# Finer-grained dependencies on the normalised activations in the input projection, interleaving of the first tile's norm with its matmuls, and earlier halo matmuls in the FFN up-projection

A Trainium2 kernel in raw Bass for eight cores, reviewed for correctness before it was run.

## The reference

~~~python
import math
import jax, jax.numpy as jnp
from jax import lax
import numpy as np
D_MODEL = 4096
BATCH = 4
SEQ = 4096
DEPTH = 1
DEC_BATCH = 8
DEC_SEQ = 2048
PAST_LEN = 128
DA_HEADS = 8
DA_HEAD_DIM = 128
DA_QK = DA_HEADS * 2 * DA_HEAD_DIM
DA_V = DA_HEADS * 2 * DA_HEAD_DIM
GLA_HEADS = 4
GLA_DK = 256
GLA_DV = 512
GLA_K = GLA_HEADS * GLA_DK
GLA_V = GLA_HEADS * GLA_DV
GLA_GATE_RANK = 16
GLA_GATE_TAU = 16.0
GLA_CHUNK = 64
D_FF = 11008
CONV_WIDTH = 3
REL_BUCKETS = 32
REL_MAX_DIST = 128
Q_BLOCK = 128
EPS = 1e-6
D_IN = DA_QK + DA_QK + DA_V + GLA_K + GLA_K + GLA_V + GLA_V + 2 * GLA_GATE_RANK + 2 * D_MODEL
kernel_name = 'hybrid_diffattn_gla_convffn_encoder'
def _rmsnorm(x, g):
    xf = x.astype(jnp.float32)
    y = xf * lax.rsqrt(jnp.mean(xf * xf, axis=-1, keepdims=True) + EPS)
    return (y * g.astype(jnp.float32)).astype(x.dtype)
def _t5_bucket(rel):
    half = REL_BUCKETS // 2
    max_exact = half // 2
    ret = jnp.where(rel > 0, half, 0)
    n = jnp.abs(rel)
    nf = jnp.maximum(n, 1).astype(jnp.float32)
    large = max_exact + (jnp.log(nf / max_exact) / math.log(REL_MAX_DIST / max_exact)
                         * (half - max_exact)).astype(jnp.int32)
    large = jnp.minimum(large, half - 1)
    return ret + jnp.where(n < max_exact, n, large)
def _diff_attention(q, k, v, rel_bias, lam):
    B, H, _, T, d = q.shape
    nq = T // Q_BLOCK
    qb = q.reshape(B, H, 2, nq, Q_BLOCK, d).transpose(3, 0, 1, 2, 4, 5)
    kpos = jnp.arange(T, dtype=jnp.int32)
    def block(args):
        i, qi = args
        qpos = i * Q_BLOCK + jnp.arange(Q_BLOCK, dtype=jnp.int32)
        bias = rel_bias[_t5_bucket(kpos[None, :] - qpos[:, None])]
        bias = jnp.transpose(bias, (2, 0, 1)).astype(jnp.float32)
        s = jnp.einsum('bhmqd,bhmkd->bhmqk', qi, k).astype(jnp.float32) + bias[None, :, None]
        p = jax.nn.softmax(s, axis=-1)
        w = p[:, :, 0] - lam * p[:, :, 1]
        return jnp.einsum('bhqk,bhkv->bhqv', w.astype(v.dtype), v)
    o = lax.map(block, (jnp.arange(nq, dtype=jnp.int32), qb))
    return o.transpose(1, 0, 3, 2, 4).reshape(B, T, H, 2 * d)
def _gla_chunked(q, k, v, log_a):
    B, H, T, dk = q.shape
    dv = v.shape[-1]
    C = GLA_CHUNK
    N = T // C
    q, k, log_a = (t.reshape(B, H, N, C, dk) for t in (q, k, log_a))
    v = v.reshape(B, H, N, C, dv)
    b = jnp.cumsum(log_a, axis=3)
    b_last = b[:, :, :, -1:, :]
    q_dec = q * jnp.exp(b)
    k_inv = k * jnp.exp(-b)
    mask = jnp.tril(jnp.ones((C, C), dtype=bool))
    att = jnp.where(mask, jnp.einsum('bhncd,bhnsd->bhncs', q_dec, k_inv), 0.0)
    o_intra = jnp.einsum('bhncs,bhnsv->bhncv', att, v)
    k_dec = k * jnp.exp(b_last - b)
    decay = jnp.exp(b_last[:, :, :, 0, :])
    def step(S, xs):
        qd, kd, vn, dn = xs
        o = jnp.einsum('bhcd,bhdv->bhcv', qd, S)
        S = dn[..., None] * S + jnp.einsum('bhcd,bhcv->bhdv', kd, vn)
        return S, o
    xs = tuple(jnp.moveaxis(t, 2, 0) for t in (q_dec, k_dec, v, decay))
    S0 = jnp.zeros((B, H, dk, dv), jnp.float32)
    _, o_inter = lax.scan(step, S0, xs)
    o = o_intra + jnp.moveaxis(o_inter, 0, 2)
    return o.reshape(B, H, T, dv)
def _depthwise_conv3(a, w, bias):
    ap = jnp.pad(a, ((0, 0), (1, 1), (0, 0)))
    return ap[:, :-2] * w[0] + ap[:, 1:-1] * w[1] + ap[:, 2:] * w[2] + bias
def _encoder_layer(x, lambda_init, rel_bias, g_mix, w_in, q_norm_g, k_norm_g, lambda_q1, lambda_k1,
                   lambda_q2, lambda_k2, da_subln_g, w_gate_fwd, b_gate_fwd, w_gate_bwd, b_gate_bwd,
                   gla_norm_g, w_branch_a, w_branch_b, w_out, g_ffn, w_up, conv_w, conv_b, w_down):
    B, T, _ = x.shape
    f32 = jnp.float32
    h = _rmsnorm(x, g_mix)
    z = h @ w_in
    widths = [DA_QK, DA_QK, DA_V, GLA_K, GLA_K, GLA_V, GLA_V, GLA_GATE_RANK, GLA_GATE_RANK, D_MODEL, D_MODEL]
    points = [int(c) for c in np.cumsum(widths)[:-1]]
    (da_q, da_k, da_v, gl_q, gl_k, gl_v, gl_r, gl_lf, gl_lb, gate_a, gate_b) = jnp.split(z, points, axis=-1)
    q = _rmsnorm(da_q.reshape(B, T, DA_HEADS, 2, DA_HEAD_DIM), q_norm_g) * (DA_HEAD_DIM ** -0.5)
    k = _rmsnorm(da_k.reshape(B, T, DA_HEADS, 2, DA_HEAD_DIM), k_norm_g)
    q = q.transpose(0, 2, 3, 1, 4)
    k = k.transpose(0, 2, 3, 1, 4)
    v = da_v.reshape(B, T, DA_HEADS, 2 * DA_HEAD_DIM).transpose(0, 2, 1, 3)
    lam = (jnp.exp(jnp.sum(lambda_q1.astype(f32) * lambda_k1.astype(f32)))
           - jnp.exp(jnp.sum(lambda_q2.astype(f32) * lambda_k2.astype(f32))) + lambda_init)
    o_a = _diff_attention(q, k, v, rel_bias, lam)
    o_a = (_rmsnorm(o_a, da_subln_g) * (1.0 - lambda_init)).reshape(B, T, DA_V)
    def heads(t, dh):
        return t.reshape(B, T, GLA_HEADS, dh).transpose(0, 2, 1, 3).astype(f32)
    gq = heads(gl_q, GLA_DK) * (GLA_DK ** -0.5)
    gk = heads(gl_k, GLA_DK)
    gv = heads(gl_v, GLA_DV)
    la_f = heads(jax.nn.log_sigmoid((gl_lf @ w_gate_fwd + b_gate_fwd).astype(f32)) / GLA_GATE_TAU, GLA_DK)
    la_b = heads(jax.nn.log_sigmoid((gl_lb @ w_gate_bwd + b_gate_bwd).astype(f32)) / GLA_GATE_TAU, GLA_DK)
    flip = lambda t: jnp.flip(t, axis=2)
    o_b = _gla_chunked(gq, gk, gv, la_f) + flip(_gla_chunked(flip(gq), flip(gk), flip(gv), flip(la_b)))
    o_b = _rmsnorm(o_b.transpose(0, 2, 1, 3), gla_norm_g).astype(x.dtype)
    o_b = (o_b * jax.nn.silu(gl_r.reshape(B, T, GLA_HEADS, GLA_DV))).reshape(B, T, GLA_V)
    merged = jax.nn.sigmoid(gate_a) * (o_a @ w_branch_a) + jax.nn.sigmoid(gate_b) * (o_b @ w_branch_b)
    x = x + merged @ w_out
    h2 = _rmsnorm(x, g_ffn)
    a, g = jnp.split(h2 @ w_up, 2, axis=-1)
    a = _depthwise_conv3(a, conv_w, conv_b)
    return x + (jax.nn.gelu(a) * g) @ w_down
def setup_inputs(seed: int = 0) -> dict:
    key = jax.random.key(seed)
    ks = jax.random.split(key, 25)
    f32 = jnp.float32
    L = DEPTH
    def nrm(k, shape, scale):
        return jax.random.normal(k, shape, f32) * scale
    def gain(k, shape):
        return 1.0 + 0.02 * jax.random.normal(k, shape, f32)
    return {
        'x_prompt': nrm(ks[0], (BATCH, SEQ, D_MODEL), 1.0),
        'x_sample': nrm(ks[1], (DEC_BATCH, DEC_SEQ, D_MODEL), 1.0),
        'rel_bias': nrm(ks[2], (REL_BUCKETS, DA_HEADS), 0.5),
        'g_mix': gain(ks[3], (L, D_MODEL)),
        'w_in': nrm(ks[4], (L, D_MODEL, D_IN), D_MODEL ** -0.5),
        'q_norm_g': gain(ks[5], (L, DA_HEAD_DIM)),
        'k_norm_g': gain(ks[6], (L, DA_HEAD_DIM)),
        'lambda_q1': nrm(ks[7], (L, DA_HEAD_DIM), 0.1),
        'lambda_k1': nrm(ks[8], (L, DA_HEAD_DIM), 0.1),
        'lambda_q2': nrm(ks[9], (L, DA_HEAD_DIM), 0.1),
        'lambda_k2': nrm(ks[10], (L, DA_HEAD_DIM), 0.1),
        'da_subln_g': gain(ks[11], (L, 2 * DA_HEAD_DIM)),
        'w_gate_fwd': nrm(ks[12], (L, GLA_GATE_RANK, GLA_K), GLA_GATE_RANK ** -0.5),
        'b_gate_fwd': nrm(ks[13], (L, GLA_K), 0.1),
        'w_gate_bwd': nrm(ks[14], (L, GLA_GATE_RANK, GLA_K), GLA_GATE_RANK ** -0.5),
        'b_gate_bwd': nrm(ks[15], (L, GLA_K), 0.1),
        'gla_norm_g': gain(ks[16], (L, GLA_DV)),
        'w_branch_a': nrm(ks[17], (L, DA_V, D_MODEL), DA_V ** -0.5),
        'w_branch_b': nrm(ks[18], (L, GLA_V, D_MODEL), GLA_V ** -0.5),
        'w_out': nrm(ks[19], (L, D_MODEL, D_MODEL), D_MODEL ** -0.5),
        'g_ffn': gain(ks[20], (L, D_MODEL)),
        'w_up': nrm(ks[21], (L, D_MODEL, 2 * D_FF), D_MODEL ** -0.5),
        'conv_w': nrm(ks[22], (L, CONV_WIDTH, D_FF), CONV_WIDTH ** -0.5),
        'conv_b': nrm(ks[23], (L, D_FF), 0.02),
        'w_down': nrm(ks[24], (L, D_FF, D_MODEL), D_FF ** -0.5),
    }
def reference(x_prompt, x_sample, rel_bias, g_mix, w_in, q_norm_g, k_norm_g, lambda_q1, lambda_k1,
              lambda_q2, lambda_k2, da_subln_g, w_gate_fwd, b_gate_fwd, w_gate_bwd, b_gate_bwd,
              gla_norm_g, w_branch_a, w_branch_b, w_out, g_ffn, w_up, conv_w, conv_b, w_down):
    y_prompt = x_prompt
    y_sample = x_sample
    for l in range(DEPTH):
        lambda_init = 0.8 - 0.6 * math.exp(-0.3 * l)
        lp = (g_mix[l], w_in[l], q_norm_g[l], k_norm_g[l], lambda_q1[l], lambda_k1[l], lambda_q2[l],
              lambda_k2[l], da_subln_g[l], w_gate_fwd[l], b_gate_fwd[l], w_gate_bwd[l], b_gate_bwd[l],
              gla_norm_g[l], w_branch_a[l], w_branch_b[l], w_out[l], g_ffn[l], w_up[l], conv_w[l],
              conv_b[l], w_down[l])
        y_prompt = _encoder_layer(y_prompt, lambda_init, rel_bias, *lp)
        y_sample = _encoder_layer(y_sample, lambda_init, rel_bias, *lp)
    return (y_prompt, y_sample)
~~~

## The kernel before

This version passed the check below.

Parts that the change does not touch are left out, as marked.

~~~python
import math
from contextlib import ExitStack
import numpy as np
import concourse.bass as bass
import concourse.mybir as mybir
from concourse.bass_utils import run_bass_kernel_spmd
F32 = mybir.dt.float32
BF16 = mybir.dt.bfloat16
AF = mybir.ActivationFunctionType
ALU = mybir.AluOpType
EPS = 1e-6
NEG = -30000.0
SHIFT = -8.0
class Dep:
    __slots__ = ("w", "r")
    def __init__(self):
        self.w = []
        self.r = []
class Op:
    __slots__ = ("eng", "fn", "deps", "signal", "isdma", "sigidx", "slot", "target")
class Prog:
    ENG = ("pe", "act", "dve", "pool", "sp")
# ... lines 23 to 87 left out
    def emit(self):
# ... lines 89 to 105 left out
        with ExitStack() as st:
            esem = {e: st.enter_context(nc.semaphore("s_" + e)) for e in self.ENG}
            dsem = {}
            for e in self.ENG:
                for s in range(min(self.K, dcount[e])):
                    dsem[(e, s)] = st.enter_context(nc.semaphore("d_%s%d" % (e, s)))
# ... lines 112 to 189 left out
def in_groups(cfg):
    HA, HG, D = cfg["HA"], cfg["HG"], cfg["D"]
    QK, GK_, GV_ = HA * 256, HG * 256, HG * 512
# ... lines 193 to 200 left out
def build(cfg, dbg=()):
    D, NT, HA, HG, DFF = cfg["D"], cfg["NT"], cfg["HA"], cfg["HG"], cfg["DFF"]
    KC = D // 128
    NB = NT // 128
    TT = 512
    NTT = NT // TT
    NQC = NT // 512
    NKT = NT // 128
    QK, GKW, GVW = HA * 256, HG * 256, HG * 512
    KCB = QK // 128
    KCG = GVW // 128
    FT = DFF // 128
    groups, DIN = in_groups(cfg)
    nc = bass.Bass("TRN2", target_bir_lowering=False)
    def din(name, shape):
        return nc.dram_tensor(name, list(shape), F32, kind="ExternalInput").ap()
    def dscr(name, shape, dt=BF16):
        kind = "ExternalOutput" if name in dbg else "Internal"
        return nc.dram_tensor(name, list(shape), dt, kind=kind).ap()
    x_in = din("x", (NT, D))
    y_out = nc.dram_tensor("y", [NT, D], F32, kind="ExternalOutput").ap()
# ... lines 222 to 248 left out
    WB = {}
# ... lines 250 to 257 left out
    QT = dscr("s_qt", (2 * HA, 128, NT))
    KT = dscr("s_kt", (2 * HA, 128, NT))
    VV = dscr("s_v", (NT, QK))
    GQT = dscr("s_gqt", (2 * HG, 128, NT))
    GKT = dscr("s_gkt", (2 * HG, 128, NT))
    GKM = dscr("s_gk", (NT, GKW))
    GVM = dscr("s_gv", (NT, GVW))
    GRM = dscr("s_gr", (NT, GVW))
    GLT = dscr("s_glt", (32, NT), F32)
    SGA = dscr("s_sga", (KC, 128, NT))
    SGB = dscr("s_sgb", (KC, 128, NT))
    OAT = dscr("s_oat", (KCB, 128, NT))
    OBT = dscr("s_obt", (KCG, 128, NT))
    OFW = dscr("s_of", (NT, GVW), F32)
    HT = dscr("s_ht", (NT // 512, 128, KC, 512))
    X1 = dscr("s_x1", (NT, D), F32)
    UBI = dscr("s_ubias", (8, 1152), F32)
    P = Prog(nc)
    es = ExitStack()
    SB_BYTES = 207 * 1024
    BIG = es.enter_context(nc.sbuf_tensor("big", [128, SB_BYTES // 2], BF16))
# ... lines 279 to 294 left out
    ps_t = es.enter_context(nc.psum_tensor("ps", [128, 4096], F32))
    ps_all = ps_t[:]
    banks = [ps_t[:, i * 512:(i + 1) * 512] for i in range(8)]
    PS = Ring(list(banks))
# ... lines 299 to 319 left out
    UE = 2048
# ... lines 321 to 328 left out
    WBD = {}
# ... lines 330 to 360 left out
    def emit_unit(u, engs):
# ... lines 362 to 367 left out
        if eng == "act":
            P.op("act", lambda e, o=a16[:, 0:n * CW], i=a32[:, 0:n * CW]: e.copy(out=o, in_=i), r=[d32], w=[d16, d4])
        else:
            P.op(eng, lambda e, o=a16[:, 0:n * CW], i=a32[:, 0:n * CW]: e.tensor_copy(out=o, in_=i), r=[d32], w=[d16, d4])
        P.dma("pool", dstap, a16[:, 0:n * CW].rearrange("p (k c) -> p k c", c=CW), r=[d16], w=[dep])
    def pump_win(upto, engs=("dve", "act")):
        while pump_state["win"] < min(upto, len(win_units)):
            for u in win_units[pump_state["win"]]:
                emit_unit(u, engs)
# ... lines 377 to 389 left out
    def norm_transpose_block(loader, g_rep, gT, xt_ring, xn_ring, ss_ring, hT, hT_dep, col0, width=128):
# ... lines 391 to 404 left out
        G = min(4, KC)
        for kg in range(KC // G):
            pa, pd = PS.next()
            pb = pa.bitcast(BF16)
            for i in range(G):
                kc = kg * G + i
                P.op("pe", lambda e, o=pb[:, i * 128:i * 128 + width], i_=na[0:width, kc * 128:(kc + 1) * 128]:
                     e.transpose(out=o, in_=i_, identity=ident_b[0:width, 0:width]), r=[nd], w=[pd])
            if g_rep is not None:
                src = pb[:, 0:G * 128].rearrange("p (g t) -> p g t", t=128)[:, :, 0:width]
                dst = hT[:, kg * G:(kg + 1) * G, col0:col0 + width]
                if kg % 2 == 0:
                    P.op("act", lambda e, o=dst, i_=src: e.copy(out=o, in_=i_), r=[pd], w=[hT_dep])
                else:
                    P.op("dve", lambda e, o=dst, i_=src: e.tensor_copy(out=o, in_=i_), r=[pd], w=[hT_dep])
            else:
                for i in range(G):
                    kc = kg * G + i
                    src = pb[:, i * 128:i * 128 + width]
                    dst = hT[:, kc, col0:col0 + width]
                    if i % 2 == 0:
                        P.op("act", lambda e, o=dst, i_=src, kc=kc: e.activation(out=o, in_=i_, func=AF.Copy,
                                                                                 scale=gT[:, kc:kc + 1]),
                             r=[pd], w=[hT_dep])
                    else:
                        P.op("dve", lambda e, o=dst, i_=src, kc=kc: e.tensor_scalar(out=o, in0=i_, scalar1=gT[:, kc:kc + 1],
                                                                                    scalar2=None, op0=ALU.mult),
                             r=[pd], w=[hT_dep])
    def mm_group(out_ps, pd, lhs_list, rhs_list, r):
        n = len(lhs_list)
        for i in range(n):
            P.op("pe", lambda e, l=lhs_list[i], rr=rhs_list[i], s=(i == 0), t=(i == n - 1):
                 e.matmul(out_ps, lhsT=l, rhs=rr, start=s, stop=t), r=r, w=[pd])
    bump[0] = base_mark
    if True:
        psb = sb
        TA = 2 * TT
        NTA = NT // TA
        a_xt, xtd = psb("a_xt", (128, D)), Dep()
        a_xst = a_xt.bitcast(BF16)[:, 0:D].rearrange("p (k t) -> p k t", t=128)
        a_xn, xnd = psb("a_xn", (128, D), BF16), Dep()
        ss_ring = Ring([psb("a_ss%d" % i, (128, 1)) for i in range(2)])
        a_gT = psb("a_gT", (128, KC))
        hT = [psb("a_hT%d" % i, (128, KC, TT), BF16) for i in range(2)]
        hT_dep = [Dep(), Dep()]
        wt_ring = Ring([psb("a_wt%d" % i, (128, KC, 512), BF16) for i in range(2)])
        wt_slices = [[Dep() for _ in range(KC)] for _ in range(2)]
        sq_ring = Ring([psb("a_sq%d" % i, (128, 512), BF16) for i in range(2)])
        rb_ring = Ring([psb("a_rb%d" % i, (128, 512)) for i in range(2)])
        st_ring = Ring([psb("a_st%d" % i, (128, 512), BF16) for i in range(5)])
        st32_ring = Ring([psb("a_st32%d" % i, (32, 512)) for i in range(2)])
        gdep = Dep()
        a_grow = a_xt[0:KC, 0:128]
        P.dma("sp", a_grow, g_mix.rearrange("o (c p) -> (o c) p", p=128), w=[gdep])
        pa, pd = PS.next()
        P.op("pe", lambda e, pa=pa: e.transpose(out=pa[:, 0:KC], in_=a_grow, identity=ident_f[0:KC, 0:KC]), r=[gdep], w=[pd])
        P.op("dve", lambda e, pa=pa: e.tensor_copy(out=a_gT, in_=pa[:, 0:KC]), r=[pd], w=[gdep])
        P.barrier()
        sdep = Dep()
        ht_dep = [Dep() for _ in range(NB)]
        flat = [(ta, name, cg, CW, kind) for ta in range(NTA) for (name, c0, n, CW, kind) in groups
                for cg in range(n // CW)]
        n_it = len(flat) // NTA
        wts = {}
        def norm_in(blk):
            r0 = blk * 128
            sa, sd = ss_ring.next()
            P.dma("sp", a_xt, x_in[r0:r0 + 128, :], w=[xtd])
            P.op("act", lambda e, sa=sa: e.activation(out=a_xn, in_=a_xt, func=AF.Square, accum_out=sa), r=[xtd], w=[sd, xnd])
            rstd_from_ss(sa, D, sd)
            P.op("dve", lambda e, sa=sa: e.tensor_scalar(out=a_xn, in0=a_xt, scalar1=sa[:, 0:1], scalar2=None, op0=ALU.mult),
                 r=[xtd, sd], w=[xnd])
        def norm_out(dst, dstd, c0):
            for kg in range(KC // min(4, KC)):
                norm_group(dst, dstd, c0, kg)
        def norm_group(dst, dstd, c0, kg):
            G = min(4, KC)
            pa, pd = PS.next()
            pb = pa.bitcast(BF16)
            for i in range(G):
                kc = kg * G + i
                P.op("pe", lambda e, o=pb[:, i * 128:(i + 1) * 128], i_=a_xn[:, kc * 128:(kc + 1) * 128]:
                     e.transpose(out=o, in_=i_, identity=ident_b), r=[xnd], w=[pd])
            src = pb[:, 0:G * 128].rearrange("p (g t) -> p g t", t=128)
            o = dst[:, kg * G:(kg + 1) * G, c0:c0 + 128]
            if kg % 2 == 0:
                P.op("act", lambda e, o=o, i_=src: e.copy(out=o, in_=i_), r=[pd], w=[dstd])
            else:
                P.op("dve", lambda e, o=o, i_=src: e.tensor_copy(out=o, in_=i_), r=[pd], w=[dstd])
        def cast_unit(u, wa, sl, k0):
            src, dstap, n, CW, dep = u
            a32, d32 = p0_t0.next()
            v32 = a32[:, 0:n * CW].rearrange("p (k c) -> p k c", c=CW)
            P.dma("sp", v32, src, w=[d32])
            eng = ("dve", "act")[pump_state["i"] % 2]
            pump_state["i"] += 1
            for k in range(n):
                o, i_, g = wa[:, k0 + k, 0:CW], v32[:, k, :], a_gT[:, k0 + k:k0 + k + 1]
                if eng == "act":
                    P.op("act", lambda e, o=o, i_=i_, g=g: e.activation(out=o, in_=i_, func=AF.Copy, scale=g),
                         r=[d32], w=[sl[k0 + k]])
                else:
                    P.op("dve", lambda e, o=o, i_=i_, g=g: e.tensor_scalar(out=o, in0=i_, scalar1=g, scalar2=None,
                                                                          op0=ALU.mult), r=[d32], w=[sl[k0 + k]])
            P.dma("pool", dstap, wa[:, k0:k0 + n, 0:CW], r=sl[k0:k0 + n], w=[dep])
        def begin_w(idx):
            ta, name, cg, CW, kind = flat[idx]
            wa, _ = wt_ring.next()
            sl = wt_slices[idx % 2]
            wts[idx] = (wa, sl)
            if ta > 0:
                P.dma("sp", wa[:, :, 0:CW], WB[name][cg], r=[WBD[(name, cg)]], w=sl)
                return []
            todo, k0 = [], 0
            for u in win_units[idx]:
                todo.append((cast_unit, u, wa, sl, k0))
                k0 += u[2]
            return todo
        def mm_sl(out_ps, pd, lhs_list, rhs_list, hd, sl):
            n = len(lhs_list)
            for i in range(n):
                P.op("pe", lambda e, l=lhs_list[i], rr=rhs_list[i], s=(i == 0), t=(i == n - 1):
                     e.matmul(out_ps, lhsT=l, rhs=rr, start=s, stop=t), r=[hd, sl[i]], w=[pd])
        def qk_tail(name, ct, t0, pa, pd, qa, qd):
            p2, p2d = PS.next()
            P.op("pe", lambda e: e.matmul(p2, lhsT=ones_b, rhs=qa, start=True, stop=True), r=[qd], w=[p2d])
            ra, rd = rb_ring.next()
            P.op("act", lambda e: e.activation(out=ra, in_=p2, func=AF.Ln, bias=eps_col, scale=1.0 / 128), r=[p2d], w=[rd])
            P.op("act", lambda e: e.activation(out=ra, in_=ra, func=AF.Exp, scale=-0.5), r=[rd], w=[rd])
            sa, sd = st_ring.next()
            gcol = gq_col[:, 0:1] if name == "q" else gq_col[:, 1:2]
            P.op("dve", lambda e: e.scalar_tensor_tensor(out=sa, in0=pa, scalar=gcol, in1=ra, op0=ALU.mult, op1=ALU.mult),
                 r=[pd, rd], w=[sd])
            P.dma("pool", (QT if name == "q" else KT)[ct, :, t0:t0 + TT], sa, r=[sd], w=[sdep])
        def gk_tail(ct, t0, sa, sd):
            p2, p2d = PS.next()
            pb = p2.bitcast(BF16)
            for b in range(TT // 128):
# ... lines 543 to 545 left out
            P.op("dve", lambda e: e.tensor_copy(out=s2, in_=pb[:, 0:512]), r=[p2d], w=[s2d])
            P.dma("pool", GKM[t0:t0 + TT, ct * 128:(ct + 1) * 128].rearrange("(b p) c -> p b c", p=128),
                  s2.rearrange("p (b c) -> p b c", c=128), r=[s2d], w=[sdep])
        tails = []
        def flush_tails(keep=0):
            while len(tails) > keep:
                f, a = tails.pop(0)
                f(*a)
        def one_group(idx, half, jb):
            ta, name, cg, CW, kind = flat[idx]
            wa, sl = wts[idx]
            wv = wa[:, :, 0:CW]
            t0 = ta * TA + half * TT
            h_, hd = hT[half], hT_dep[half]
            pa, pd = PS.next()
            if kind.startswith("tm"):
                b = jb
                mm_sl(pa[:, 0:CW], pd, [h_[:, kc, b * 128:(b + 1) * 128] for kc in range(KC)],
                      [wv[:, kc, :] for kc in range(KC)], hd, sl)
                flush_tails()
                sa, sd = st_ring.next()
# ... lines 567 to 573 left out
            M = min(128, CW)
            ct = cg * max(1, CW // 128) + jb
            mm_sl(pa[0:M, :], pd, [wv[:, kc, jb * 128:jb * 128 + M] for kc in range(KC)],
                  [h_[:, kc, :] for kc in range(KC)], hd, sl)
            flush_tails()
            if kind == "fm_qk":
                qa, qd = sq_ring.next()
                P.op("act", lambda e: e.activation(out=qa, in_=pa, func=AF.Square), r=[pd], w=[qd])
                tails.append((qk_tail, (name, ct, t0, pa, pd, qa, qd)))
            elif kind == "fm_plain":
                sa, sd = st_ring.next()
                sc = 256.0 ** -0.5 if name == "gq" else 1.0
                P.op("act", lambda e: e.activation(out=sa, in_=pa, func=AF.Copy, scale=sc), r=[pd], w=[sd])
                P.dma("pool", (GQT if name == "gq" else GKT)[ct, :, t0:t0 + TT], sa, r=[sd], w=[sdep])
                if name == "gk":
                    tails.append((gk_tail, (ct, t0, sa, sd)))
            elif kind == "fm_sig":
                sa, sd = st_ring.next()
                P.op("act", lambda e: e.activation(out=sa, in_=pa, func=AF.Sigmoid), r=[pd], w=[sd])
                P.dma("pool", (SGA if name == "ga" else SGB)[ct, :, t0:t0 + TT], sa, r=[sd], w=[sdep])
            elif kind == "fm_glr":
                sa, sd = st32_ring.next()
                P.op("dve", lambda e: e.tensor_copy(out=sa, in_=pa[0:32, :]), r=[pd], w=[sd])
                P.dma("pool", GLT[:, t0:t0 + TT], sa, r=[sd], w=[sdep])
        rp = {"ld": 0, "q": []}
        def rest_load():
            src, dstap, n, CW, dep = rest_units[rp["ld"]]
            a32, d32 = p0_s32.next()
            P.dma("sp", a32[:, 0:n * CW].rearrange("p (k c) -> p k c", c=CW), src, w=[d32])
            rp["q"].append((rest_units[rp["ld"]], a32, d32))
            rp["ld"] += 1
        def rest_cast():
            (src, dstap, n, CW, dep), a32, d32 = rp["q"].pop(0)
            a16, d16 = p0_s16.next()
            P.op("dve", lambda e: e.tensor_copy(out=a16[:, 0:n * CW], in_=a32[:, 0:n * CW]), r=[d32], w=[d16, d4])
            P.dma("pool", dstap, a16[:, 0:n * CW].rearrange("p (k c) -> p k c", c=CW), r=[d16], w=[dep])
            pump_state["rest"] += 1
        def rest_step():
            more = rp["ld"] < len(rest_units)
            if rp["q"] and (len(rp["q"]) >= 3 or not more):
                rest_cast()
            if more:
                rest_load()
        def norm_jobs(ta):
            out = []
            for blk in range(ta * 8, ta * 8 + 8):
                sq = {}
                def load(blk=blk):
                    P.dma("sp", a_xt, x_in[blk * 128:(blk + 1) * 128, :], w=[xtd])
                def stat(sq=sq):
                    sq["s"] = ss_ring.next()
                    sa, sd = sq["s"]
                    P.op("act", lambda e: e.activation(out=a_xn, in_=a_xt, func=AF.Square, accum_out=sa), r=[xtd],
                         w=[sd, xnd])
                    rstd_from_ss(sa, D, sd)
                def scale(sq=sq):
                    sa, sd = sq["s"]
                    P.op("dve", lambda e: e.tensor_scalar(out=a_xn, in0=a_xt, scalar1=sa[:, 0:1], scalar2=None,
                                                          op0=ALU.mult), r=[xtd, sd], w=[xnd])
                def store(blk=blk):
                    P.dma("pool", HT[blk // 4, :, :, (blk % 4) * 128:(blk % 4 + 1) * 128], a_xst, r=[xtd], w=[ht_dep[blk]])
                out += [load, stat, scale]
                out += [lambda kg=kg: norm_group(a_xst, xtd, 0, kg) for kg in range(KC // min(4, KC))]
                out += [store]
            return out
        for f, *a in begin_w(0):
            f(*a)
        for blk in range(8):
            norm_in(blk)
            norm_out(hT[blk // 4], hT_dep[blk // 4], (blk % 4) * 128)
        slots_tile = sum((n // CW) * 2 * (TT // 128 if kind.startswith("tm") else max(1, CW // 128))
                         for (name, c0, n, CW, kind) in groups)
        acc = {"r": 0, "n": 0}
        njobs, n_all = [], 0
        for idx in range(len(flat)):
            ta, name, cg, CW, kind = flat[idx]
            it = idx % n_it
            if it == 0:
                njobs = norm_jobs(ta + 1) if ta + 1 < NTA else []
                n_all = len(njobs)
                acc["n"] = 0
            units = begin_w(idx + 1) if idx + 1 < len(flat) else []
            n_j = TT // 128 if kind.startswith("tm") else max(1, CW // 128)
            per = -(-len(units) // (2 * n_j))
            for half in range(2):
                for jb in range(n_j):
                    for _ in range(per):
                        if units:
                            f, *a = units.pop(0)
                            f(*a)
                    one_group(idx, half, jb)
                    if ta > 0:
                        acc["r"] += len(rest_units) + 4
                        while acc["r"] >= slots_tile * (NTA - 1):
                            acc["r"] -= slots_tile * (NTA - 1)
                            rest_step()
                    acc["n"] += n_all
                    while acc["n"] >= slots_tile - 8 * n_j and njobs:
                        acc["n"] -= slots_tile - 8 * n_j
                        njobs.pop(0)()
                if it == n_it - 1:
                    if ta + 1 < NTA:
                        while njobs:
                            njobs.pop(0)()
                        flush_tails()
                        bl = (ta + 1) * 8 + half * 4
                        P.dma("sp", hT[half], HT[bl // 4], r=ht_dep[bl:bl + 4], w=[hT_dep[half]])
            wts.pop(idx)
        while rp["q"] or rp["ld"] < len(rest_units):
            rest_step()
        flush_tails()
        P.barrier()
    if "stopA" in dbg:
        P.finish()
        P.emit()
        es.close()
        return nc
    bump[0] = base_mark
    if True:
        NG = NT // 1024
        NSL = 2 * NG
        WB_ = 704
        PS_S = Ring([ps_all[:, 0:1024], ps_all[:, 1024:2048]])
        PS_T = Ring(list(banks[4:6]))
        PS_O = Ring(list(banks[6:8]))
# ... lines 699 to 715 left out
        p_aps = [sb("b_p%d" % i, (128, 2, NT), BF16) for i in range(3)]
        p_deps = [[[Dep() for _ in range(NG)] for _ in range(2)] for _ in range(3)]
        wt_ring = Ring([sb("b_wt%d" % i, (128, 1024), BF16) for i in range(4)])
        z_ring = Ring([sb("b_z%d" % i, (128, 2, NG)) for i in range(4)])
# ... lines 720 to 726 left out
        jk_ring = Ring([sb("b_junk%d" % i, (128, 256), BF16) for i in range(2)])
        sd0 = Dep()
        P.dma("sp", lamv, lam_in, w=[sd0])
        P.dma("sp", gsub, da_subln_g.partition_broadcast(128)[:, 0, :], w=[sd0])
# ... lines 731 to 745 left out
        pa, pd = PS_T.next()
        P.op("pe", lambda e: e.matmul(pa[:, 0:1], lhsT=ones_f[0:1, :], rhs=lams[:, 2:3], start=True, stop=True),
             r=[sd0], w=[pd])
        P.op("dve", lambda e: e.tensor_copy(out=neglam, in_=pa[:, 0:1]), r=[pd], w=[sd0])
# ... lines 750 to 755 left out
        for ch in range(3):
            pa, pd = PS_T.next()
            P.op("pe", lambda e, pa=pa, ch=ch: e.matmul(pa[0:8, 0:384], lhsT=relb, rhs=onehot[:, ch * 384:(ch + 1) * 384],
                                                        start=True, stop=True), r=[sd0], w=[pd])
            P.op("dve", lambda e, pa=pa, ch=ch: e.tensor_copy(out=ub_sb[:, ch * 384:(ch + 1) * 384], in_=pa[0:8, 0:384]),
                 r=[pd], w=[sd0])
# ... lines 762 to 795 left out
        NU = len(units)
        U = [dict() for _ in range(NU)]
# ... lines 798 to 952 left out
    if True:
        G2 = 2 * HG
        XG = min(4, G2)
        NXT = G2 // XG
        XT = Ring([ps_all[:, 0:1024], ps_all[:, 1024:2048]])
        PO = Ring([b for b in banks[4:6]])
        KV = Ring([b for b in banks[6:8]])
# ... lines 960 to 964 left out
        S = [sb("c_S%d" % d, (128, G2, 512)) for d in range(2)]
# ... lines 966 to 1027 left out
        def g_loads(di, i):
            t0 = block_of(di, i) * 128
            T = {}
# ... lines 1031 to 1250 left out
    if True:
        NH = NTT - 1
        CWD = min(512, D)
        NJ = CWD // 128
        NBT = TT // 128
        KB = 8
        G = min(4, KC)
        PSM = Ring(list(PS.aps[0:6]))
        PST = Ring(list(PS.aps[6:8]))
# ... lines 1260 to 1280 left out
        AH = sb("e_ah", (128, FT, 16))
# ... lines 1282 to 1304 left out
        oat_d, obt_d, mT_d = Dep(), Dep(), Dep()
        def w_chunk(src, n, cw_, dep):
            k = wr["i"] % wr["n"]
            wr["i"] += 1
# ... lines 1309 to 1311 left out
        def w_chunks(name, cg, kcn, cw_):
            return [(k0,) + w_chunk(WB[name][cg, :, k0:min(kcn, k0 + KB), :], min(kcn, k0 + KB) - k0, cw_, WBD[(name, cg)])
                    for k0 in range(0, kcn, KB)]
        def mm_part(out_ps, pd, pairs, r, first, last):
            n = len(pairs)
            for i, (l, rr) in enumerate(pairs):
                P.op("pe", lambda e, l=l, rr=rr, s=(first and i == 0), t=(last and i == n - 1):
                     e.matmul(out_ps, lhsT=l, rhs=rr, start=s, stop=t), r=r, w=[pd])
        def e_norm_in(loader, w):
# ... lines 1321 to 1325 left out
            P.op("dve", lambda e: e.tensor_scalar(out=e_xn[0:w, :], in0=e_xt[0:w, :], scalar1=sa[0:w, 0:1], scalar2=None,
                                                  op0=ALU.mult), r=[ext_d, sd], w=[exn_d])
        def e_norm_out(kg, dst, dstd, c0, w):
            pa, pd = PST.next()
            pb = pa.bitcast(BF16)
# ... lines 1331 to 1334 left out
            for i in range(G):
# ... lines 1336 to 1340 left out
                else:
                    P.op("dve", lambda e, o=o, i_=i_, g=g: e.tensor_scalar(out=o, in0=i_, scalar1=g, scalar2=None,
                                                                          op0=ALU.mult), r=[pd], w=[dstd])
        def norm_jobs(tt):
            ins, outs = [], []
            for b in range(NBT):
# ... lines 1347 to 1350 left out
            return ins, outs
        def tm_stage(ncg, load, kcn, lhs, lhs_r, res, res_r, dst, dst_w, tt, nxt):
            ins, outs = norm_jobs(nxt) if nxt is not None else ([], [])
            todo = []
            for cg in range(ncg):
# ... lines 1356 to 1366 left out
                for ci in range(nch):
                    k0 = ci * KB
                    n = min(kcn, k0 + KB) - k0
                    wv, wd = load(cg, k0, n)
                    if ci == min(nch - 1, nch // 2):
                        for b in range(NBT):
                            xp, xpd = r_xp.next()
                            r0 = tt * TT + b * 128
                            P.dma("sp", xp, res[r0:r0 + 128, cg * CWD:(cg + 1) * CWD], r=res_r, w=[xpd])
                            xps.append((xp, xpd, r0))
                    for b in range(NBT):
                        pa, pd = banks_[b]
                        pairs = [(lhs[:, k0 + i, b * 128:(b + 1) * 128], wv[:, i, :]) for i in range(n)]
                        for i, (l, rr) in enumerate(pairs):
                            P.op("pe", lambda e, l=l, rr=rr, pa=pa, s=(k0 + i == 0), t=(k0 + i == kcn - 1):
                                 e.matmul(pa[:, 0:CWD], lhsT=l, rhs=rr, start=s, stop=t), r=[wd, lhs_r(k0 + i)], w=[pd])
                        if todo and not hold:
                            todo.pop(0)()
                for b in range(NBT):
                    pa, pd = banks_[b]
# ... lines 1387 to 1389 left out
                    P.dma("pool", dst[r0:r0 + 128, cg * CWD:(cg + 1) * CWD], xp, r=[xpd], w=dst_w)
            for i_ in ins:
                while todo:
                    todo.pop(0)()
                i_()
                todo += outs.pop(0)
            while todo:
                todo.pop(0)()
        for tt in range(NTT):
            t0 = tt * TT
            P.dma("sp", oat, OAT[:, :, t0:t0 + TT].rearrange("k p t -> p k t"), w=[oat_d])
            P.dma("sp", obt, OBT[:, :, t0:t0 + TT].rearrange("k p t -> p k t"), w=[obt_d])
            for cg in range(D // CWD):
                wav = w_chunks("bra", cg, KCB, CWD)
                wbv = w_chunks("brb", cg, KCG, CWD)
                for j in range(NJ):
                    ct = cg * NJ + j
                    sga_, sgad = r_sg.next()
                    sgb_, sgbd = r_sg.next()
                    P.dma("sp", sga_, SGA[ct, :, t0:t0 + TT], w=[sgad])
                    P.dma("sp", sgb_, SGB[ct, :, t0:t0 + TT], w=[sgbd])
                    res_ = []
                    for (chs, x_, xd_, kcn) in ((wav, oat, oat_d, KCB), (wbv, obt, obt_d, KCG)):
                        pa, pd = PSM.next()
                        for (k0, wv, wd) in chs:
                            n = wv.shape[1]
                            mm_part(pa, pd, [(wv[:, i, j * 128:(j + 1) * 128], x_[:, k0 + i, :]) for i in range(n)],
                                    [wd, xd_], k0 == 0, k0 + n == kcn)
                        res_.append((pa, pd))
                    (pa, pd), (pb_, pbd) = res_
                    t1, t1d = r_t.next()
# ... lines 1421 to 1423 left out
                    P.op("dve", lambda e, t2=t2, pb_=pb_, sgb_=sgb_: e.tensor_tensor(out=t2, in0=pb_, in1=sgb_, op=ALU.mult),
                         r=[pbd, sgbd], w=[t2d])
                    P.op("pool", lambda e, t1=t1, t2=t2, ct=ct: e.tensor_tensor(out=mT[:, ct, :], in0=t1, in1=t2, op=ALU.add),
                         r=[t1d, t2d], w=[mT_d])
            tm_stage(D // CWD, lambda cg, k0, n: w_chunk(WB["out"][cg, :, k0:k0 + n, :], n, CWD, WBD[("out", cg)]), KC,
                     mT, lambda kc: mT_d, x_in, [], X1, [x1d[tt]], tt, 0 if tt == NTT - 1 else None)
        if "stopD" in dbg:
            P.finish()
            P.emit()
            es.close()
            return nc
        P.pending["dve"] |= set(P.last_compute.values()) | set(P.dma_since)
        P.op("dve", lambda e: e.memset(r_c.aps[0][:, 0:1], 0.0), w=list(r_c.deps))
        wr["i"], wr["n"] = 0, len(w_lo)
        ydep = Dep()
        def halo_load():
            X1v = X1.rearrange("(j t) d -> j t d", t=TT)
            P.op("dve", lambda e: e.memset(e_xt[0:16, :], 0.0), w=[ext_d])
            P.dma("sp", e_xt[0:NH, :], X1v[0:NH, TT - 1, :], r=x1d, w=[ext_d])
            P.dma("sp", e_xt[8:8 + NH, :], X1v[1:NH + 1, 0, :], r=x1d, w=[ext_d])
        def up_tail(tt, ct, pa, pd, pg_, pgd, wa_, wad):
            if tt == 0:
                ph_, phd = PST.next()
                mm_part(ph_[:, 0:16], phd, [(wa_[:, kc, :], h2Th[:, kc, :]) for kc in range(KC)], [wad, h2Th_d], True, True)
                P.op("dve", lambda e: e.tensor_tensor(out=AH[:, ct, :], in0=ph_[:, 0:16], in1=flags[:, 16:32], op=ALU.mult),
                     r=[phd], w=[ah_d])
            c_, cd = r_c.next()
            u_, ud = r_u.next()
            P.op("act", lambda e: e.activation(out=c_, in_=pa, func=AF.Identity, bias=cw[:, 3, ct:ct + 1],
                                               scale=cw[:, 1, ct:ct + 1]), r=[pd], w=[cd])
            P.op("dve", lambda e: e.scalar_tensor_tensor(
                out=c_[:, 1:TT], in0=pa[:, 0:TT - 1], scalar=cw[:, 0, ct:ct + 1], in1=c_[:, 1:TT],
                op0=ALU.mult, op1=ALU.add), r=[pd, cd], w=[cd])
            P.op("dve", lambda e: e.scalar_tensor_tensor(
                out=c_[:, 0:TT - 1], in0=pa[:, 1:TT], scalar=cw[:, 2, ct:ct + 1], in1=c_[:, 0:TT - 1],
                op0=ALU.mult, op1=ALU.add), r=[pd, cd], w=[cd])
            if tt >= 1:
                P.op("dve", lambda e: e.scalar_tensor_tensor(
                    out=c_[:, 0:1], in0=AH[:, ct, tt - 1:tt], scalar=cw[:, 0, ct:ct + 1], in1=c_[:, 0:1],
                    op0=ALU.mult, op1=ALU.add), r=[ah_d, cd], w=[cd])
            if tt <= NTT - 2:
                P.op("dve", lambda e: e.scalar_tensor_tensor(
                    out=c_[:, TT - 1:TT], in0=AH[:, ct, 8 + tt:9 + tt], scalar=cw[:, 2, ct:ct + 1], in1=c_[:, TT - 1:TT],
                    op0=ALU.mult, op1=ALU.add), r=[ah_d, cd], w=[cd])
            P.op("dve", lambda e: e.tensor_tensor(out=u_, in0=c_, in1=c_, op=ALU.mult), r=[cd], w=[ud])
            P.op("dve", lambda e: e.tensor_scalar(out=u_, in0=u_, scalar1=0.044715, scalar2=1.0,
                                                  op0=ALU.mult, op1=ALU.add), r=[ud], w=[ud])
            P.op("dve", lambda e: e.tensor_tensor(out=u_, in0=u_, in1=c_, op=ALU.mult), r=[cd, ud], w=[ud])
            P.op("act", lambda e: e.activation(out=u_, in_=u_, func=AF.Sigmoid, scale=1.5957691216057308),
                 r=[ud], w=[ud])
            P.op("dve", lambda e: e.tensor_tensor(out=u_, in0=u_, in1=c_, op=ALU.mult), r=[cd, ud], w=[ud])
            P.op("dve", lambda e: e.tensor_tensor(out=act[:, ct, :], in0=u_, in1=pg_, op=ALU.mult),
                 r=[ud, pgd], w=[act_d[ct]])
        for tt in range(NTT):
            tails_e = []
            for ct in range(FT):
                wa_, wad = w_chunk(WB["upa"][ct], KC, 128, WBD[("upa", ct)])
                wg_, wgd = w_chunk(WB["upg"][ct], KC, 128, WBD[("upg", ct)])
                pa, pd = PSM.next()
                mm_part(pa, pd, [(wa_[:, kc, :], h2T[:, kc, :]) for kc in range(KC)], [wad, h2T_d], True, True)
                pg_, pgd = PSM.next()
                mm_part(pg_, pgd, [(wg_[:, kc, :], h2T[:, kc, :]) for kc in range(KC)], [wgd, h2T_d], True, True)
                if tt == 0 and ct == 0:
                    e_norm_in(halo_load, 16)
                if tt == 0 and ct == min(1, FT - 1):
                    for kg in range(KC // G):
                        e_norm_out(kg, h2Th, h2Th_d, 0, 16)
                tails_e.append((tt, ct, pa, pd, pg_, pgd, wa_, wad))
                if len(tails_e) > 1:
                    up_tail(*tails_e.pop(0))
            while tails_e:
                up_tail(*tails_e.pop(0))
            tm_stage(D // CWD, lambda cg, k0, n: w_chunk(WB["down"][cg, :, k0:k0 + n, :], n, CWD, WBD[("down", cg)]), FT,
                     act, lambda kc: act_d[kc], X1, [x1d[tt]], y_out, [ydep], tt, tt + 1 if tt + 1 < NTT else None)
    P.finish()
    P.emit()
    es.close()
    return nc
PHASES = {}
def core_flags_np(cfg, is_sample):
    fl = np.zeros((128, 32), np.float32)
    fl[:, 0] = NEG if is_sample else 0.0
    fl[:, 1] = 0.0 if is_sample else 1.0
# ... lines 1507 to 1512 left out
_NC_CACHE = {}
def kernel(x_prompt, x_sample, rel_bias, g_mix, w_in, q_norm_g, k_norm_g, lambda_q1, lambda_k1, lambda_q2, lambda_k2,
# ... lines 1515 to 1528 left out
    NT, D = cfg["NT"], cfg["D"]
    in_maps = []
    for c in range(8):
# ... lines 1532 to 1536 left out
        m["core_flags"] = core_flags_np(cfg, c >= 4)
        in_maps.append(m)
    if "nc" not in _NC_CACHE:
        _NC_CACHE["nc"] = build(cfg)
    res = run_bass_kernel_spmd(_NC_CACHE["nc"], in_maps, core_ids=list(range(8)))
    yp = np.stack([np.asarray(res.results[c]["y"], dtype=np.float32) for c in range(4)])
    ys = np.concatenate([np.asarray(res.results[c]["y"], dtype=np.float32).reshape(2, NT // 2, D) for c in range(4, 8)])
    return (yp, ys)
~~~

## The change

The change shortens the PE's wait at the start of the input projection. Each `hT` half gets `HP` dependency objects, so a matmul waits only for its own slice of the contraction. Only the first four token blocks are normalised up front, and the other four are normalised between the first weight group's matmuls; later `hT` reloads are split into `HP` DMAs. In the FFN, the 16-column halo matmul moves out of `up_tail` to sit beside the up-projection matmuls that use the same weights, so that the DVE finds it finished.

~~~diff
--- before.py
+++ after.py
@@ -445,9 +445,10 @@
         a_xn, xnd = psb("a_xn", (128, D), BF16), Dep()
         ss_ring = Ring([psb("a_ss%d" % i, (128, 1)) for i in range(2)])
         a_gT = psb("a_gT", (128, KC))
         hT = [psb("a_hT%d" % i, (128, KC, TT), BF16) for i in range(2)]
-        hT_dep = [Dep(), Dep()]
+        HP = min(4, KC)
+        hT_dep = [[Dep() for _ in range(HP)] for _ in range(2)]
         wt_ring = Ring([psb("a_wt%d" % i, (128, KC, 512), BF16) for i in range(2)])
         wt_slices = [[Dep() for _ in range(KC)] for _ in range(2)]
         sq_ring = Ring([psb("a_sq%d" % i, (128, 512), BF16) for i in range(2)])
         rb_ring = Ring([psb("a_rb%d" % i, (128, 512)) for i in range(2)])
@@ -478,8 +479,12 @@
             for kg in range(KC // min(4, KC)):
                 norm_group(dst, dstd, c0, kg)
         def norm_group(dst, dstd, c0, kg):
             G = min(4, KC)
+            if isinstance(dstd, list):
+                dstd = dstd[kg * G * HP // KC:(kg * G + G - 1) * HP // KC + 1]
+            else:
+                dstd = [dstd]
             pa, pd = PS.next()
             pb = pa.bitcast(BF16)
             for i in range(G):
                 kc = kg * G + i
@@ -487,11 +492,11 @@
                      e.transpose(out=o, in_=i_, identity=ident_b), r=[xnd], w=[pd])
             src = pb[:, 0:G * 128].rearrange("p (g t) -> p g t", t=128)
             o = dst[:, kg * G:(kg + 1) * G, c0:c0 + 128]
             if kg % 2 == 0:
-                P.op("act", lambda e, o=o, i_=src: e.copy(out=o, in_=i_), r=[pd], w=[dstd])
+                P.op("act", lambda e, o=o, i_=src: e.copy(out=o, in_=i_), r=[pd], w=dstd)
             else:
-                P.op("dve", lambda e, o=o, i_=src: e.tensor_copy(out=o, in_=i_), r=[pd], w=[dstd])
+                P.op("dve", lambda e, o=o, i_=src: e.tensor_copy(out=o, in_=i_), r=[pd], w=dstd)
         def cast_unit(u, wa, sl, k0):
             src, dstap, n, CW, dep = u
             a32, d32 = p0_t0.next()
             v32 = a32[:, 0:n * CW].rearrange("p (k c) -> p k c", c=CW)
@@ -523,9 +528,9 @@
         def mm_sl(out_ps, pd, lhs_list, rhs_list, hd, sl):
             n = len(lhs_list)
             for i in range(n):
                 P.op("pe", lambda e, l=lhs_list[i], rr=rhs_list[i], s=(i == 0), t=(i == n - 1):
-                     e.matmul(out_ps, lhsT=l, rhs=rr, start=s, stop=t), r=[hd, sl[i]], w=[pd])
+                     e.matmul(out_ps, lhsT=l, rhs=rr, start=s, stop=t), r=[hd[i * HP // KC], sl[i]], w=[pd])
         def qk_tail(name, ct, t0, pa, pd, qa, qd):
             p2, p2d = PS.next()
             P.op("pe", lambda e: e.matmul(p2, lhsT=ones_b, rhs=qa, start=True, stop=True), r=[qd], w=[p2d])
             ra, rd = rb_ring.next()
@@ -637,11 +642,15 @@
                 out += [store]
             return out
         for f, *a in begin_w(0):
             f(*a)
-        for blk in range(8):
+        first_norm = list(range(8))
+        def norm_first():
+            blk = first_norm.pop(0)
             norm_in(blk)
             norm_out(hT[blk // 4], hT_dep[blk // 4], (blk % 4) * 128)
+        for _ in range(4):
+            norm_first()
         slots_tile = sum((n // CW) * 2 * (TT // 128 if kind.startswith("tm") else max(1, CW // 128))
                          for (name, c0, n, CW, kind) in groups)
         acc = {"r": 0, "n": 0}
         njobs, n_all = [], 0
@@ -661,8 +670,11 @@
                         if units:
                             f, *a = units.pop(0)
                             f(*a)
                     one_group(idx, half, jb)
+                    for _ in range(-(-4 // n_j)):
+                        if first_norm:
+                            norm_first()
                     if ta > 0:
                         acc["r"] += len(rest_units) + 4
                         while acc["r"] >= slots_tile * (NTA - 1):
                             acc["r"] -= slots_tile * (NTA - 1)
@@ -676,9 +688,11 @@
                         while njobs:
                             njobs.pop(0)()
                         flush_tails()
                         bl = (ta + 1) * 8 + half * 4
-                        P.dma("sp", hT[half], HT[bl // 4], r=ht_dep[bl:bl + 4], w=[hT_dep[half]])
+                        for hp in range(HP):
+                            ks = slice(hp * KC // HP, (hp + 1) * KC // HP)
+                            P.dma("sp", hT[half][:, ks, :], HT[bl // 4, :, ks, :], r=ht_dep[bl:bl + 4], w=[hT_dep[half][hp]])
             wts.pop(idx)
         while rp["q"] or rp["ld"] < len(rest_units):
             rest_step()
         flush_tails()
@@ -1440,12 +1454,15 @@
             X1v = X1.rearrange("(j t) d -> j t d", t=TT)
             P.op("dve", lambda e: e.memset(e_xt[0:16, :], 0.0), w=[ext_d])
             P.dma("sp", e_xt[0:NH, :], X1v[0:NH, TT - 1, :], r=x1d, w=[ext_d])
             P.dma("sp", e_xt[8:8 + NH, :], X1v[1:NH + 1, 0, :], r=x1d, w=[ext_d])
-        def up_tail(tt, ct, pa, pd, pg_, pgd, wa_, wad):
+        def up_halo(wa_, wad):
+            ph_, phd = PST.next()
+            mm_part(ph_[:, 0:16], phd, [(wa_[:, kc, :], h2Th[:, kc, :]) for kc in range(KC)], [wad, h2Th_d], True, True)
+            return ph_, phd
+        def up_tail(tt, ct, pa, pd, pg_, pgd, hal):
             if tt == 0:
-                ph_, phd = PST.next()
-                mm_part(ph_[:, 0:16], phd, [(wa_[:, kc, :], h2Th[:, kc, :]) for kc in range(KC)], [wad, h2Th_d], True, True)
+                ph_, phd = hal
                 P.op("dve", lambda e: e.tensor_tensor(out=AH[:, ct, :], in0=ph_[:, 0:16], in1=flags[:, 16:32], op=ALU.mult),
                      r=[phd], w=[ah_d])
             c_, cd = r_c.next()
             u_, ud = r_u.next()
@@ -1475,21 +1492,29 @@
             P.op("dve", lambda e: e.tensor_tensor(out=act[:, ct, :], in0=u_, in1=pg_, op=ALU.mult),
                  r=[ud, pgd], w=[act_d[ct]])
         for tt in range(NTT):
             tails_e = []
+            early = []
             for ct in range(FT):
                 wa_, wad = w_chunk(WB["upa"][ct], KC, 128, WBD[("upa", ct)])
                 wg_, wgd = w_chunk(WB["upg"][ct], KC, 128, WBD[("upg", ct)])
                 pa, pd = PSM.next()
                 mm_part(pa, pd, [(wa_[:, kc, :], h2T[:, kc, :]) for kc in range(KC)], [wad, h2T_d], True, True)
+                hal_ = []
+                if tt == 0 and ct < min(1, FT - 1):
+                    early.append((wa_, wad, hal_))
+                elif tt == 0 and ct > min(1, FT - 1):
+                    hal_ += up_halo(wa_, wad)
                 pg_, pgd = PSM.next()
                 mm_part(pg_, pgd, [(wg_[:, kc, :], h2T[:, kc, :]) for kc in range(KC)], [wgd, h2T_d], True, True)
                 if tt == 0 and ct == 0:
                     e_norm_in(halo_load, 16)
                 if tt == 0 and ct == min(1, FT - 1):
                     for kg in range(KC // G):
                         e_norm_out(kg, h2Th, h2Th_d, 0, 16)
-                tails_e.append((tt, ct, pa, pd, pg_, pgd, wa_, wad))
+                    for w0, w0d, hal in early + [(wa_, wad, hal_)]:
+                        hal += up_halo(w0, w0d)
+                tails_e.append((tt, ct, pa, pd, pg_, pgd, hal_))
                 if len(tails_e) > 1:
                     up_tail(*tails_e.pop(0))
             while tails_e:
                 up_tail(*tails_e.pop(0))
~~~

## The check

The check is the build for the chip, then a run in the instruction-level simulator with its race detector on. The run must end, and the outputs must be finite and agree with the reference within bounds. The ways it can end:

A. it passes
B. a data race: two accesses to the same memory (SBUF, PSUM or DRAM) that nothing orders, a PSUM bank conflict among them
C. a semaphore race: a wait that different increments can meet, or an increment or clear that is not ordered with a wait and can change what the wait sees
D. deadlock or hang: instructions wait on each other for ever, whether the build finds the cycle, the simulator stops, or the run times out
E. NaN or inf turns up in an output or on the way
F. wrong values: finite, but they differ from the reference by more than the check allows
G. a read of memory that was never written or still holds another tile's data, or an access out of bounds
H. the build refuses the kernel: no space, an operand or instruction that the hardware rules do not allow, or a check of the builder such as low-precision accumulation
I. the chip stops the program with an error

## The review, before the run

**Split dependencies.** With D=4096, KC=32, G=4 and HP=4. `norm_group` takes `dstd[kg*G*HP//KC : (kg*G+G-1)*HP//KC+1]`, which is the single index kg//2. `mm_sl` reads `hd[i*HP//KC]`, which is i//8, and the reload covers `ks` = 8·hp to 8·hp+8. The three agree. For KC=4 the one group covers all four objects. `xtd` is a plain `Dep` and takes the else branch. Safe.

**HT reload.** Each of the four DMAs reads `ht_dep[bl:bl+4]` and writes its own object. Shapes match. Safe.

**FFN halo.** PST has two banks. At ct=1 the eight `e_norm_out` calls come first, then the halo for ct=0 (bank X) and ct=1 (bank Y), then `up_tail(0)` reads X. At ct=2 the halo reuses X after that read was emitted, and `up_tail(1)` reads Y. Two halos are outstanding and each is read before its bank returns. `hal += up_halo(...)` extends the shared list in place. `wa_` of ct=0 is used after ct=1's two `w_chunk` calls, as before. Safe.

**First norm against the second half.** For n_j of 4, 2 or 1, `-(-4 // n_j)` finishes blocks 4 to 7 within half 0, before half 1 reads `hT[1]`. Safe.

**First norm against `norm_jobs(1)`.** Both use the single `a_xt` and `a_xn`. At full size n_all=96, slots_tile=322 if every wide group uses CW=512, and the threshold is 322−32=290. After three slots the sum is 288, so the first `load` pops in slot 4, after the last `norm_first`. That is safe by a margin of 2. At a small size with a second tile it breaks. With KC=4 and about 66 slots, n_all=40 and the threshold is 34, so `load` pops in slot 1. `norm_first` then replaces `a_xt` before `stat` reads it.

**PS banks against deferred tails: the least trusted place.** `PS = Ring(list(banks))` has eight banks. For `fm_qk`, `one_group` queues `tails.append((qk_tail, (name, ct, t0, pa, pd, qa, qd)))`. The tail later reads the bank again: `scalar_tensor_tensor(out=sa, in0=pa, ...)`. It is flushed only after the next group's `mm_sl`. The new `norm_first()` runs in between, and its `norm_out` makes KC//G = 8 `PS.next()` calls.

Assuming a round-robin ring:
- jb=0: `pa` is allocation i and the norm takes i+1 to i+8. Allocation i+8 is the same bank, so kg=7 transposes into it.
- jb=1 to 3: `pa` is j, the flushed tail's `p2` is j+1, and the norm takes j+2 to j+9. Allocation j+8 (kg=6) lands on `pa`.

The dependencies do not help. The transpose waits only for the Square already emitted on `pd`, and the tail then waits for the transpose. Every access is ordered, so the race detector has nothing to report.

Each clobber writes 512 bf16 values, which is 256 fp32 columns of the bank. `qa` still holds the true squares, but `pa` columns 0 to 255 are pairs of normalised x values read as fp32. These are finite and of order one.

If "q" leads the groups, as the column order suggests, QT is wrong for ct 0 to 3 (heads 0 and 1, both maps) on the first 256 tokens of each core. Subln rescales the resulting attention output, so the error stays order one on a quarter of those tokens' attention features. That is roughly a quarter of their output magnitude, or about 6% over the whole output.

The old code ran all eight norms before any tail existed. Its interleaved `njobs` take about one bank every few slots.

**What could save it.** A first group other than `fm_qk` would leave no PSUM-holding tail; `gk_tail` holds SBUF. `in_groups` is not shown. A very loose tolerance would also hide it.

**Deadlock, space, NaN.** Emission order is a valid total order, no SBUF is added, and the garbage is finite.

Chances: A 11%, B 2%, C 1%, D 1%, E 2%, F 80%, G 1%, H 1%, I 1%.

Forecast: F

## The result

The version gave wrong values.

~~~text
output 0 (4, 4096, 4096): relative error 6.566e-02 (under 2e-2 is asked for); farthest at (3, 41, 665): -0.8945449590682983 for 0.9315108060836792
output 1 (8, 2048, 4096): relative error 6.404e-02 (under 2e-2 is asked for); farthest at (0, 119, 3569): 0.6273320913314819 for -1.1669644117355347
~~~

## The repair

A later version passed the same check. Against the failing version:

~~~diff
--- before.py
+++ after.py
@@ -639,18 +639,19 @@
                     P.dma("pool", HT[blk // 4, :, :, (blk % 4) * 128:(blk % 4 + 1) * 128], a_xst, r=[xtd], w=[ht_dep[blk]])
                 out += [load, stat, scale]
                 out += [lambda kg=kg: norm_group(a_xst, xtd, 0, kg) for kg in range(KC // min(4, KC))]
                 out += [store]
             return out
         for f, *a in begin_w(0):
             f(*a)
         first_norm = list(range(8))
         def norm_first():
+            flush_tails()
             blk = first_norm.pop(0)
             norm_in(blk)
             norm_out(hT[blk // 4], hT_dep[blk // 4], (blk % 4) * 128)
         for _ in range(4):
             norm_first()
         slots_tile = sum((n // CW) * 2 * (TT // 128 if kind.startswith("tm") else max(1, CW // 128))
                          for (name, c0, n, CW, kind) in groups)
         acc = {"r": 0, "n": 0}
         njobs, n_all = [], 0
@@ -674,19 +675,19 @@
                     for _ in range(-(-4 // n_j)):
                         if first_norm:
                             norm_first()
                     if ta > 0:
                         acc["r"] += len(rest_units) + 4
                         while acc["r"] >= slots_tile * (NTA - 1):
                             acc["r"] -= slots_tile * (NTA - 1)
                             rest_step()
                     acc["n"] += n_all
-                    while acc["n"] >= slots_tile - 8 * n_j and njobs:
+                    while acc["n"] >= slots_tile - 8 * n_j and njobs and not first_norm:
                         acc["n"] -= slots_tile - 8 * n_j
                         njobs.pop(0)()
                 if it == n_it - 1:
                     if ta + 1 < NTA:
                         while njobs:
                             njobs.pop(0)()
                         flush_tails()
                         bl = (ta + 1) * 8 + half * 4
                         for hp in range(HP):
~~~

## Which parts matter

Each of these was run through the same check:

- only the part of the repair at lines 648 to 648 (from `blk = first_norm.pop(0)`) of the failing version: passed the check
- only the part of the repair at lines 683 to 683 (from `while acc["n"] >= slots_tile - 8 * n_j and njobs:`) of the failing version: gave wrong values, as before

## Why

**The fault.** PSUM banks in the input projection come from `PS = Ring(list(banks))`, eight of them. A `fm_qk` group does not finish with its bank inside `one_group`. It queues `tails.append((qk_tail, (name, ct, t0, pa, pd, qa, qd)))`, and the tail later reads the product itself through `scalar_tensor_tensor(out=sa, in0=pa, ...)`. Inside the first weight group the tail is emitted by `flush_tails()` only after the next group's `mm_sl`. A bank with a queued tail therefore survives only if fewer than eight `PS.next()` calls, the tail's own for `p2` included, fall before that read.

The change put `norm_first()` directly after `one_group(idx, half, jb)`. Its `norm_out` loops over `KC // min(4, KC)` groups, which is 8 for KC = 32, and each `norm_group` calls `PS.next()`.

Count the first weight group with n_j = 4 and a round-robin ring:

- jb = 0: `pa` is allocation i and no tail is waiting. The norm takes i+1 to i+8, and i+8 is `pa`'s bank again (kg = 7).
- jb = 1 to 3: `pa` is j, the flushed tail's `p2` is j+1, and the norm takes j+2 to j+9. Allocation j+8 (kg = 6) is `pa`'s bank.

Each time, the transposes overwrite a product that the tail still has to read. The dependency tracker sees only emitted operations. The transposes wait for the emitted Square on `pd`, and the tail, emitted later, waits for the transposes. All accesses are ordered, so the race detector has nothing to report.

**The message.** Four transposes of 128 bf16 columns cover 512 bf16 values, which is 256 fp32 columns of the bank. `qa` keeps the true squares, but `pa` columns 0 to 255 become pairs of normalised activations read as fp32. They are finite and of ordinary size. In an fm group the columns are tokens, so the first 256 tokens of each core get wrong q values for ct 0 to 3.

The farthest points, (3, 41, 665) and (0, 119, 3569), lie at tokens 41 and 119, inside that range. 256 of 4096 tokens is 1/16, whose square root is 0.25, so, if the check's relative error is a ratio of norms over the whole output, 6.566e-02 and 6.404e-02 mean about 26% on the damaged tokens. Both outputs have one damaged stretch of 256 tokens per core, which fits their near-equal errors.

**The repair.** `flush_tails()` at the head of `norm_first` emits the queued tail before the norm allocates any bank. The norm still comes round to `pa`'s bank, but the tail's read now precedes the transposes in emission order, so `pd` makes the transposes wait for it. That is a cure: the order of the values is right, and no check was loosened. This line alone passed the check.

The guard `and not first_norm` has nothing to do with this failure: alone it gave wrong values as before. It protects the single `a_xt` and `a_xn` from being used by `norm_jobs` and `norm_first` together. At full size, with 512-wide groups, slots_tile is 322, n_all is 96 and the threshold is 290. The first job then pops in slot 4, when `first_norm` is already empty. At a small KC with a second tile it could pop earlier; not run.

Since the one line sufficed, the split `hT_dep`, the four-part reload and the earlier halo matmuls did not cause the failure.

**Not settled.** The bodies of `in_groups` and of the ring are left out above, so the place of q at the head of the groups and the round-robin order are inferences, though the token range and the one-line cure agree with them. No dump of QT shows which columns were damaged.

## On a chip

Yes, it would do the same harm on a chip: the instruction order itself puts the transposes into the bank before the tail reads it, so every run would give the same kind of wrong q values with no error. This rests on the code, and on the PSUM page of the Trainium skill, which says that a 2-byte PE transpose overwrites its destination and never accumulates.

## The review in hindsight

The review named the cause and the right letter. The deciding step was counting bank allocations between the queueing of a tail and its flush: "Allocation i+8 is the same bank, so kg=7 transposes into it." It then explained why ordering did not help: "The transpose waits only for the Square already emitted on `pd`, and the tail then waits for the transpose." Its estimate of "about 6% over the whole output" matches the reported 6.566e-02 and 6.404e-02, and the farthest points fall within the 256 tokens it named.

It also judged the overlap with `norm_jobs(1)` safe at full size "by a margin of 2" and broken at a small size. The run with only the guard, which stayed wrong, and the run with only the flush, which passed, agree with the full-size half. The small-size half was not run.

It marked the left-out group order and the ring's rotation as assumptions, which was correct.

## What to carry to other kernels

When work that allocates from a ring is moved between the point where an operation is queued and the point where it is emitted, count the ring's allocations after the one that gave the operation its buffer and up to its last read, those the queued operation itself makes included, and compare the count with the ring's length. A dependency tracker that records only emitted operations cannot protect a buffer for a reader that still sits in a Python list, and a race detector has nothing to report when every access is ordered. Emitting the deferred readers before the new allocations removed the fault here.
